# A change to a kernel

A Trainium2 kernel in raw Bass. Each change is traced through the code before it is run; then its result is given, and at the end why.

## The inputs

From the reference program:

~~~python
D_MODEL = 1024
BATCH = 1
SEQ = 256
DEPTH = 1
DEC_BATCH = 1
DEC_SEQ = 1024
PAST_LEN = 256
GRID_W = 64
N_HEADS = 8
HEAD_DIM = 64
V_DIM = 2 * HEAD_DIM
ATTN_WIDTH = N_HEADS * V_DIM
D_HYENA = D_MODEL // 2
HYENA_ORDER = 2
FILTER_EMB = 33
FILTER_HIDDEN = 64
D_FF = 4 * D_MODEL
ROPE_THETA = 10000.0
EPS = 1e-6
Q_BLOCK = 128
DECAY_TARGET = 1e-2
FAST_DECAY_PCT = 0.3
SLOW_DECAY_PCT = 1.5
Q_COLS = N_HEADS * 2 * HEAD_DIM
K_COLS = N_HEADS * 2 * HEAD_DIM
V_COLS = N_HEADS * V_DIM
HY_COLS = 3 * D_HYENA
GATE_COLS = 2 * D_MODEL
IN_COLS = Q_COLS + K_COLS + V_COLS + HY_COLS + GATE_COLS
SPLITS = (Q_COLS, Q_COLS + K_COLS, Q_COLS + K_COLS + V_COLS, Q_COLS + K_COLS + V_COLS + HY_COLS)
kernel_name = "diff_hyena_prefix_dit_step"
~~~

The reference program's inputs, by name, type and shape:

~~~text
x_prompt: float32 [1, 256, 1024]
x_sample: float32 [1, 1024, 1024]
cache_k: float32 [1, 1, 256, 8, 2, 64]
cache_v: float32 [1, 1, 256, 8, 128]
c: float32 [1, 1024]
c_ctx: float32 [1024]
w_ada: float32 [1, 1024, 6144]
b_ada: float32 [1, 6144]
norm1_g: float32 [1, 1024]
norm2_g: float32 [1, 1024]
w_in: float32 [1, 1024, 6656]
lam_q1: float32 [1, 64]
lam_k1: float32 [1, 64]
lam_q2: float32 [1, 64]
lam_k2: float32 [1, 64]
attn_subln_g: float32 [1, 128]
conv_w: float32 [1, 3, 1536]
conv_b: float32 [1, 1536]
filt_w1: float32 [1, 33, 64]
filt_b1: float32 [1, 64]
filt_w2: float32 [1, 64, 64]
filt_b2: float32 [1, 64]
filt_w3: float32 [1, 64, 2048]
filt_freq: float32 [1, 64]
hy_bias: float32 [1, 2, 512]
w_br_attn: float32 [1, 1024, 1024]
w_br_hy: float32 [1, 512, 1024]
w_out: float32 [1, 1024, 1024]
w_up: float32 [1, 1024, 4096]
w_down: float32 [1, 4096, 1024]
final_g: float32 [1024]
~~~

## The kernel

This version passes the check below. Parts that the changes do not touch are left out, as marked.

~~~python
from contextlib import ExitStack, contextmanager
import math
import numpy as np
import concourse.bass as bass
from concourse import mybir
F32 = mybir.dt.float32
F32R = mybir.dt.float32r
ALU = mybir.AluOpType
ACT = mybir.ActivationFunctionType
AX = mybir.AxisListType
P = 128
D = 1024
KD = D // P
CTX, LAT, PAST = 256, 1024, 256
T = CTX + LAT
TT = T // P
SEGS = [(0, CTX), (CTX, LAT)]
# ... lines 18 to 20 left out
HEADS, HD, VD = 8, 64, 128
# ... lines 22 to 33 left out
class Room:
    def __init__(self, nc, name, ctx):
        self.nc, self.name, self.ctx, self.sems = nc, name, ctx, []
    def sb(self, name, shape, dt=F32):
        return self.ctx.enter_context(self.nc.sbuf_tensor(f"{self.name}_{name}", shape, dt))
    def bank(self, name):
        return self.ctx.enter_context(self.nc.psum_tensor(f"{self.name}_{name}", [P, 512], F32))
    def sem(self, name):
        self.sems.append(self.nc.alloc_semaphore(name=f"{self.name}_{name}"))
        return self.sems[-1]
# ... lines 44 to 53 left out
def stage_consts(nc, g):
    LAM_INIT = 0.8 - 0.6 * math.exp(0.0)
    with stage(nc, "cst") as st:
        loaded, cleared, made, sig, done, lam_mm, lam_e = (
            st.sem(n) for n in ("loaded", "cleared", "made", "sig", "done", "lam_mm", "lam_e"))
# ... lines 59 to 91 left out
        def _(dve):
# ... lines 93 to 98 left out
            step(dve.tensor_tensor(g.silu[:], sg[:], raw[:], ALU.mult))
            step(dve.tensor_scalar(g.subln[:], g.subln[:], 1.0 - LAM_INIT, None, ALU.mult))
            dve.wait_ge(lam_mm, 1)
            step(dve.tensor_copy(lam_b[:], bank[:, 0:2 * HD]))
            step(dve.tensor_tensor(lam_p[:].rearrange("p a d -> p (a d)"), lam_b[:], bank[:, 2 * HD:4 * HD], ALU.mult))
            step(dve.tensor_reduce(lam_s[:], lam_p[:], AX.X, ALU.add))
            dve.wait_ge(lam_e, 1)
            step(dve.scalar_tensor_tensor(out=g.neg_lam[:], in0=lam_x[:, 1:2], scalar=-LAM_INIT, in1=lam_x[:, 0:1],
                                          op0=ALU.add, op1=ALU.subtract))
def stage_norm1(nc, g, h_hi, h_lo):
    with stage(nc, "n1") as st:
# ... lines 110 to 115 left out
        w_in, w_used, x_in, mod_mm, mod_done, ab_done = (
            st.sem(n) for n in ("w_in", "w_used", "x_in", "mod_mm", "mod_done", "ab_done"))
        w_ins = [w_in, st.sem("w_in1")]
# ... lines 119 to 138 left out
        def _(dve):
            dve.wait_ge(w_used, FIRST_ADA // NW)
            for s in range(2):
                m = dve.tensor_tensor(g.mod[:, 0:FIRST_ADA, s], pm[:, :, s], g.bada[:, 0:FIRST_ADA], ALU.add)
            m.then_inc(mod_done, 1)
            dve.wait_ge(mod_done, 1)
            for s in range(2):
                m = dve.scalar_tensor_tensor(out=ab[:, 0, :, s], in0=g.mod[:, KD:2 * KD, s], scalar=1.0,
                                             in1=g.n1[:], op0=ALU.add, op1=ALU.mult)
# ... lines 148 to 160 left out
def norm_buffers(st):
# ... lines 162 to 172 left out
    (b.squared, b.summed, b.token_sums, b.var_done, b.std_done, b.rstd_done, b.diag_done, b.spread, b.xn_done,
     b.hf_done, b.hi_done, b.lo_done) = (
        st.sem(n) for n in ("squared", "summed", "token_sums", "var_done", "std_done", "rstd_done", "diag_done",
# ... lines 176 to 184 left out
def norm_sum_dve(dve, g, b):
    for k in range(KD):
# ... lines 187 to 189 left out
        else:
            dve.wait_ge(b.summed, k)
            dve.tensor_tensor(b.acc[:], b.acc[:], b.sq[:, k % 2], ALU.add).then_inc(b.summed, 1)
    dve.wait_ge(b.token_sums, 1)
    dve.tensor_scalar(b.var[:], b.p_sum[:], 1.0 / D, EPS, ALU.mult, ALU.add).then_inc(b.var_done, 1)
# ... lines 195 to 197 left out
    for t in range(TT):
        m = dve.tensor_scalar(b.diag[:, t], g.ident[:], b.rstd[:, t:t + 1], None, ALU.mult)
# ... lines 200 to 203 left out
        mm = pe.matmul(b.p_sum[:, t:t + 1], b.acc[:, t * P:(t + 1) * P], g.ones[:, 0:1], start=True, stop=True)
    mm.then_inc(b.token_sums, 1)
    pe.wait_ge(b.diag_done, 1)
    for c, (at, n) in enumerate(CHUNKS):
# ... lines 208 to 211 left out
def norm_apply_dve(dve, x, b, affine):
    dve.wait_ge(b.spread, 1)
    for k in range(KD):
        if k >= 2:
            dve.wait_ge(b.lo_done, k - 1)
        for c, (at, n) in enumerate(CHUNKS):
            m = dve.tensor_tensor(b.xn[:, k % 2, at:at + n], x[:, k, at:at + n], b.p_r[c][:, 0:n], ALU.mult)
        m.then_inc(b.xn_done, 1)
        dve.wait_ge(b.xn_done, k + 1)
        for s, (at, n) in enumerate(SEGS):
            a, sh = affine(k, s)
            m = dve.tensor_scalar(b.hf[:, k % 2, at:at + n], b.xn[:, k % 2, at:at + n], a, sh, ALU.mult,
                                  ALU.add)
        m.then_inc(b.hf_done, 1)
def split_hi_act(act, b, hi):
    for k in range(KD):
        act.wait_ge(b.hf_done, k + 1)
        act.activation(hi[:, k, :], b.hf[:, k % 2], ACT.Copy).then_inc(b.hi_done, 1)
def split_lo_pool(pool, b, hi, lo):
    for k in range(KD):
        pool.wait_ge(b.hi_done, k + 1)
        pool.tensor_tensor(lo[:, k, :], b.hf[:, k % 2], hi[:, k, :], ALU.subtract).then_inc(b.lo_done, 1)
    pool.wait_ge(b.lo_done, KD)
def products(pe, out, w_hi, w_lo, x_hi, x_lo, first, last):
    pe.matmul(out, w_hi, x_hi, start=first, stop=False)
    pe.matmul(out, w_hi, x_lo, start=False, stop=False)
    return pe.matmul(out, w_lo, x_hi, start=False, stop=last)
def stage_project(nc, g, h_hi, h_lo):
# ... lines 240 to 242 left out
    with stage(nc, "prj") as st:
# ... lines 244 to 251 left out
        raw_in = [st.sem(f"raw_in{s}") for s in range(2)]
        wa_in = [st.sem(f"wa_in{s}") for s in range(2)]
        stored = [st.sem(f"stored{s}") for s in range(2)]
        hi_done, lo_done, chunk_mm, evac, ada_mm, ada_out, fin = (
            st.sem(n) for n in ("hi_done", "lo_done", "chunk_mm", "evac", "ada_mm", "ada_out", "fin"))
# ... lines 257 to 287 left out
        def _(act):
            def split(i, s):
                act.wait_ge(raw_in[s], 16 * i + 16)
                act.activation(w_hi[s][:], raw[s][:], ACT.Copy).then_inc(hi_done, 1)
            for s in range(2):
                split(0, s)
            with act.Fori(1, N // 2) as i:
                for s in range(2):
                    act.wait_ge(chunk_mm, (2 * i + s - 1) * NC)
                    split(i, s)
        @block.gpsimd
        def _(pool):
            with pool.Fori(0, N // 2) as i:
                for s in range(2):
                    pool.wait_ge(hi_done, 2 * i + s + 1)
                    pool.tensor_tensor(w_lo[s][:], raw[s][:], w_hi[s][:], ALU.subtract).then_inc(lo_done, 1)
# ... lines 304 to 328 left out
        def _(dve):
# ... lines 330 to 346 left out
            for s in range(2):
                m = dve.tensor_tensor(g.mod[:, FIRST_ADA:ADA_U, s], mod2[:, :, s], g.bada[:, FIRST_ADA:ADA_U],
                                      ALU.add)
            m.then_inc(fin, 1)
            dve.wait_ge(fin, 1)
def stage_values(nc, g, h_hi, h_lo):
    NB = D // 512
    with stage(nc, "val") as st:
# ... lines 355 to 359 left out
        raw_in = [st.sem(f"raw_in{j}") for j in range(2)]
        stored = [st.sem(f"stored{s}") for s in range(4)]
        hi_done, lo_done, mm_done, evac = (st.sem(n) for n in ("hi_done", "lo_done", "mm_done", "evac"))
# ... lines 363 to 381 left out
        def _(act):
            for n in range(NB):
                if n:
                    act.wait_ge(mm_done, n * TT)
                for j in range(2):
                    act.wait_ge(raw_in[j], 16 * (n + 1))
                    act.activation(w_hi[:, j * 4:j * 4 + 4, :], raw[j][:], ACT.Copy).then_inc(hi_done, 1)
        @block.gpsimd
        def _(pool):
            for n in range(NB * 2):
                pool.wait_ge(hi_done, n + 1)
                j = n % 2
                pool.tensor_tensor(w_lo[:, j * 4:j * 4 + 4, :], raw[j][:], w_hi[:, j * 4:j * 4 + 4, :],
                                   ALU.subtract).then_inc(lo_done, 1)
# ... lines 396 to 409 left out
        @block.vector
        def _(dve):
            for o in range(NB * TT):
                dve.wait_ge(mm_done, o + 1)
                if o >= 4:
                    dve.wait_ge(stored[o % 4], 16 * (o // 4))
                dve.tensor_copy(ob[o % 4][:], bank[o % 4][:]).then_inc(evac, 1)
CTX_Q, LAT_Q = CTX // P, LAT // P
UNITS = CTX_Q + LAT_Q
KEYS = CTX + PAST + LAT
PAIR = 2 * UNITS
TBLOCKS = 4
def unit_keys(u):
    return (0, CTX) if u % UNITS < CTX_Q else (CTX, PAST + LAT)
def key_chunks(n):
    return [(at, min(512, n - at)) for at in range(0, n, 512)]
def block_groups(u):
    nb = unit_keys(u)[1] // P
    return [(at, min(TBLOCKS, nb - at)) for at in range(0, nb, TBLOCKS)]
GROUPS_BEFORE, A_BEFORE, B_BEFORE = [0], [0], [0]
for _u in range(PAIR):
    _n = len(block_groups(_u))
    GROUPS_BEFORE.append(GROUPS_BEFORE[-1] + _n)
    B_BEFORE.append(B_BEFORE[-1] + _n // 2)
    A_BEFORE.append(A_BEFORE[-1] + _n - _n // 2)
PAIR_GROUPS, PAIR_A, PAIR_B = GROUPS_BEFORE[PAIR], A_BEFORE[PAIR], B_BEFORE[PAIR]
SPLIT_AT = 6
def stage_attention(nc, g, o_all, l0_all):
    with stage(nc, "att") as st:
        q_cos, q_sin = st.sb("qcos", [P, T]), st.sb("qsin", [P, LAT])
        k_cos, k_sin = st.sb("kcos", [P, LAT]), st.sb("ksin", [P, LAT])
        q_raw = [st.sb(f"qraw{s}", [P, T]) for s in range(2)]
        q_swp = [st.sb(f"qswp{s}", [P, LAT]) for s in range(2)]
        k_raw = [st.sb(f"kraw{s}", [P, KEYS]) for s in range(2)]
        k_swp = [st.sb(f"kswp{s}", [P, LAT]) for s in range(2)]
        v = [st.sb(f"v{s}", [P, KEYS // P, VD]) for s in range(2)]
        q_hi, q_lo = ([st.sb(f"q{x}{s}", [P, T], F32R) for s in range(2)] for x in ("hi", "lo"))
# ... lines 447 to 453 stand in the diff
        bank_a, bank_b = st.bank("turn_a"), st.bank("turn_b")
        tables_in, q_in, k_in, v_in = st.sem("tables_in"), *([st.sem(f"{n}_in{s}") for s in range(2)] for n in "qkv")
        prep, rotated, ready, split = (st.sem(n) for n in ("prep", "rotated", "ready", "split"))
        qk = [st.sem(f"qk{m}") for m in range(2)]
        maxed = [st.sem(f"maxed{m}") for m in range(2)]
# ... lines 459 to 468 stand in the diff
                sp.dma_start(q_raw[s][:], g.projT[h]).then_inc(q_in[s], 16)
                sp.dma_start(k_raw[s][:, 0:CTX], g.projT[h + HEADS, :, 0:CTX]).then_inc(k_in[s], 16)
                sp.dma_start(k_raw[s][:, CTX:CTX + PAST], g.d["cache_kT"][h]).then_inc(k_in[s], 16)
                sp.dma_start(k_raw[s][:, CTX + PAST:], g.projT[h + HEADS, :, CTX:]).then_inc(k_in[s], 16)
                for b in range(4):
                    dst, src = slice(32 * b, 32 * b + 32), slice(32 * (b ^ 1), 32 * (b ^ 1) + 32)
                    sp.dma_start(q_swp[s][dst], g.projT[h, src, CTX:]).then_inc(q_in[s], 16)
                    sp.dma_start(k_swp[s][dst], g.projT[h + HEADS, src, CTX:]).then_inc(k_in[s], 16)
            def load_v(h, s):
                sp.dma_start(v[s][:, 0:2], g.v_heads[h, :, 0:2]).then_inc(v_in[s], 16)
                sp.dma_start(v[s][:, 2:4], g.d["cache_v"][h]).then_inc(v_in[s], 16)
                sp.dma_start(v[s][:, 4:], g.v_heads[h, :, 2:]).then_inc(v_in[s], 16)
            for t, src in ((q_cos, g.d["q_cos"]), (q_sin, g.d["q_sin"]), (k_cos, g.d["k_cos"]), (k_sin, g.d["k_sin"])):
                sp.dma_start(t[:], src).then_inc(tables_in, 16)
# ... lines 483 to 488 stand in the diff
                    load_qk(2 * i + s, s)
                    sp.wait_ge(pv, (2 * i + s - 1) * UNITS)
# ... lines 491 to 511 stand in the diff
            head(HEADS // 2 - 1, 1)
        @block.tensor
        def _(pe):
# ... lines 515 to 520 stand in the diff
                    pe.wait_ge(exped[m], i * PAIR + u)
                rows = slice(HD * m, HD * m + HD)
                for at, n in key_chunks(nk):
                    keys = slice(key0 + at, key0 + at + n)
                    mm = products(pe, scores[m][:, at:at + n], q_hi[s][rows, col:col + P], q_lo[s][rows, col:col + P],
                                  k_hi[s][rows, keys], k_lo[s][rows, keys], True, True)
                mm.then_inc(qk[m], 1)
            def turn(i, u, r, first):
                at, nb = block_groups(u)[r]
                if r == 0:
                    pe.wait_ge(combined, i * PAIR + u + 1)
                    if not first:
                        pe.wait_ge(moved_a, i * PAIR_A + A_BEFORE[u])
                elif r == 1:
                    if not first:
                        pe.wait_ge(o_out, i * PAIR + u)
                else:
                    pe.wait_ge(moved_a, i * PAIR_A + A_BEFORE[u] + 1)
                bank = bank_b if r == 1 else bank_a
                for b in range(nb):
                    mm = pe.transpose(bank[:, b * P:(b + 1) * P], a[:, (at + b) * P:(at + b + 1) * P], g.ident[:])
                mm.then_inc(turned, 1)
            def values(i, u):
                s = u // UNITS
                nb = unit_keys(u)[1] // P
                if u % UNITS == 0:
                    pe.wait_ge(v_in[s], 48 * (i + 1))
                pe.wait_ge(moved_a, i * PAIR_A + A_BEFORE[u + 1])
                if len(block_groups(u)) > 1:
                    pe.wait_ge(moved_b, i * PAIR_B + B_BEFORE[u + 1])
# ... lines 551 to 576 stand in the diff
            def exp_map(i, u, m, first):
                nk = unit_keys(u)[1]
                act.wait_ge(maxed[m], i * PAIR + u + 1)
                if not first:
                    act.wait_ge(combined, i * PAIR + u)
# ... lines 582 to 597 stand in the diff
            def output(i, u):
                act.wait_ge(pv, i * PAIR + u + 1)
                act.activation(o_all[:, bass.ds(i * PAIR + u, 1), :].rearrange("p u e -> p (u e)"), bank_b[:, 0:VD],
# ... lines 601 to 617 stand in the diff
                        split_head(i + 1, 0, False)
            split_head(0, 0, True)
            body(0, True, False)
# ... lines 621 to 628 stand in the diff
            def row_max(i, u, m, first):
                nk = unit_keys(u)[1]
                dve.wait_ge(qk[m], i * PAIR + u + 1)
                if not first:
                    dve.wait_ge(exped[m], i * PAIR + u)
                dve.tensor_reduce(nmax[:, m:m + 1], scores[m][:, 0:nk], AX.X, ALU.max, negate=True
                                  ).then_inc(maxed[m], 1)
# ... lines 636 to 644 stand in the diff
                c = i * PAIR + u
                for m in range(2):
                    dve.wait_ge(exped[m], c + 1)
                dve.reciprocal(rl1[:], l1[:]).then_inc(small, 1)
                dve.wait_ge(small, 2 * c + 1)
                dve.scalar_tensor_tensor(out=coef[:], in0=l0_all[:, bass.ds(c, 1)], scalar=rl1[:], in1=g.neg_lam[:],
                                         op0=ALU.mult, op1=ALU.mult).then_inc(small, 1)
                dve.wait_ge(small, 2 * c + 2)
                if not first:
                    dve.wait_ge(turned, i * PAIR_GROUPS + GROUPS_BEFORE[u])
                dve.scalar_tensor_tensor(out=a[:, 0:nk], in0=e[1][:, 0:nk], scalar=coef[:], in1=e[0][:, 0:nk],
# ... lines 656 to 671 stand in the diff
    N = HEADS * UNITS
    G = 2
    NG = N // G
    HG = UNITS // G
    with stage(nc, "an") as st:
        sq = st.sb("sq", [P, 2, UNITS, VD])
        ss, e2, var, std, scale = (st.sb(n, [P, N]) for n in ("ss", "e2", "var", "std", "scale"))
        oT = st.sb("oT", [P, 2, T])
        banks = [st.bank(f"t{i}") for i in range(4)]
        squared, summed, small, stdd, scaled, turned, out = (
            st.sem(n) for n in ("squared", "summed", "small", "stdd", "scaled", "turned", "out"))
        stored = [st.sem(f"stored{s}") for s in range(2)]
        block = st.block()
        @block.sync
        def _(sp):
            for h in range(HEADS):
                sp.wait_ge(out, (h + 1) * HG)
                sp.dma_start(g.oT[h], oT[:, h % 2]).then_inc(stored[h % 2], 16)
            for s in range(2):
                sp.wait_ge(stored[s], 16 * HEADS // 2)
        @block.scalar
        def _(act):
            for h in range(HEADS):
                if h >= 2:
                    act.wait_ge(summed, h - 1)
                act.activation(sq[:, h % 2], o_all[:, h * UNITS:(h + 1) * UNITS, :], ACT.Square).then_inc(squared, 1)
            act.wait_ge(small, 2)
            act.activation(std[:], var[:], ACT.Sqrt).then_inc(stdd, 1)
            for n in range(NG):
                h, u = divmod(n, HG)
                act.wait_ge(turned, n + 1)
                if h >= 2 and u == 0:
                    act.wait_ge(stored[h % 2], 16 * (h // 2))
                act.activation(oT[:, h % 2, u * G * P:(u + 1) * G * P], banks[n % 4][:, 0:G * P], ACT.Copy,
                               scale=g.subln[:]).then_inc(out, 1)
        @block.vector
        def _(dve):
            dve.tensor_tensor(e2[:], l0_all[:], l0_all[:], ALU.mult).then_inc(small, 1)
            for h in range(HEADS):
                dve.wait_ge(squared, h + 1)
                dve.tensor_reduce(ss[:, h * UNITS:(h + 1) * UNITS], sq[:, h % 2], AX.X, ALU.add).then_inc(summed, 1)
            dve.wait_ge(small, 1)
            dve.wait_ge(summed, HEADS)
            dve.scalar_tensor_tensor(out=var[:], in0=e2[:], scalar=EPS * VD, in1=ss[:], op0=ALU.mult, op1=ALU.add
# ... lines 716 to 719 left out
            for n in range(N):
                m = dve.tensor_scalar(o_all[:, n], o_all[:, n], scale[:, n:n + 1], VD ** 0.5, ALU.mult, ALU.mult)
# ... lines 722 to 732 left out
LAT_FT, CTX_FT = LAT // P, CTX // P
FTILES = LAT_FT + CTX_FT
HALF_T = [LAT // 2 // P, CTX // 2 // P]
# ... lines 736 to 752 left out
def stage_filters(nc, g):
    N = CTX + LAT
    NB = 4
    UN = filter_units()
    with stage(nc, "flt") as st:
# ... lines 758 to 777 left out
        names = ("loaded mlp_mm mlp hs w3s taps copied mixed split_hi split_lo tab_hi tab_lo spec_mm scaled fix made").split()
        loaded, mlp_mm, mlp, hs, w3s, taps, copied, mixed, split_hi, split_lo, tab_hi, tab_lo, spec_mm, scaled, fix, made = (
            st.sem(x) for x in names)
        raw_in = [st.sem(f"raw_in{s}") for s in range(2)]
        stored = [st.sem(f"stored{s}") for s in range(2)]
# ... lines 783 to 860 left out
        def _(act):
            act.wait_ge(loaded, 16 * LOADS)
            act.activation(w3_hi[:], w3[:], ACT.Copy).then_inc(w3s, 1)
# ... lines 864 to 867 left out
            act.activation(h_hi[:], h[:], ACT.Copy).then_inc(hs, 1)
            def table(m):
# ... lines 870 to 872 left out
                act.activation(t_hi[m % 2][:], raw[m % 2][:], ACT.Copy).then_inc(tab_hi, 1)
            for o in range(2):
                if o:
                    act.wait_ge(spec_mm, len(UN))
                for p in range(PAIRS):
# ... lines 878 to 881 left out
                    for i in range(2):
                        a = act.activation(cb[:, i], bank[2 * i + 1][:], ACT.Copy)
                    a.then_inc(copied, 1)
                    for i, x in enumerate(slots(p)):
                        if i == 0:
                            act.wait_ge(made, k + 1)
                        act.activation(x_hi[:, x], eo[:, i], ACT.Copy).then_inc(split_hi, 1)
# ... lines 889 to 891 left out
        def _(pool):
            pool.wait_ge(w3s, 1)
            pool.tensor_tensor(w3_lo[:], w3[:], w3_hi[:], ALU.subtract).then_inc(w3s, 1)
            pool.wait_ge(hs, 1)
            pool.tensor_tensor(h_lo[:], h[:], h_hi[:], ALU.subtract).then_inc(hs, 1)
            for o in range(2):
                for p in range(PAIRS):
                    for i, x in enumerate(slots(p)):
                        pool.wait_ge(split_hi, o * SLOTS[PAIRS] + SLOTS[p] + i + 1)
                        pool.tensor_tensor(x_lo[:, x], eo[:, i], x_hi[:, x], ALU.subtract).then_inc(split_lo, 1)
                for u in range(len(UN)):
                    m = o * len(UN) + u
                    pool.wait_ge(tab_hi, m + 1)
                    pool.tensor_tensor(t_lo[m % 2][:], raw[m % 2][:], t_hi[m % 2][:], ALU.subtract).then_inc(tab_lo, 1)
        @block.vector
        def _(dve):
            dve.wait_ge(loaded, 16 * LOADS)
            for layer in range(2):
                dve.wait_ge(mlp_mm, layer + 1)
                base = 5 * layer
                for i, (at, m) in enumerate(MLP_CH):
                    a = dve.tensor_scalar(y[:, at:at + m], bank[i][0:HID, 0:m], vec[:, layer:layer + 1], vec[:, 2:3],
                                          ALU.add, ALU.mult)
                a.then_inc(mlp, 1)
                dve.wait_ge(mlp, base + 1)
                dve.tensor_scalar(n[:], y[:], 1 / (2 * math.pi), ROUND, ALU.mult, ALU.add).then_inc(fix, 1)
                dve.wait_ge(fix, 2 * layer + 1)
                dve.tensor_scalar(n[:], n[:], -ROUND, None, ALU.add).then_inc(fix, 1)
                dve.wait_ge(fix, 2 * layer + 2)
                dve.scalar_tensor_tensor(out=y[:], in0=n[:], scalar=-TWO_PI_HI, in1=y[:], op0=ALU.mult, op1=ALU.add
                                         ).then_inc(mlp, 1)
                dve.wait_ge(mlp, base + 2)
                dve.scalar_tensor_tensor(out=y[:], in0=n[:], scalar=-TWO_PI_LO, in1=y[:], op0=ALU.mult, op1=ALU.add
# ... lines 925 to 932 left out
            def pair(o, p):
# ... lines 934 to 938 left out
                for i in range(2):
                    dve.tensor_tensor(t[:, i], bank[2 * i][:], cb[:, i], ALU.add)
                    a = dve.tensor_tensor(t[:, 2 + i], bank[2 * i][:], cb[:, i], ALU.subtract)
# ... lines 942 to 944 left out
                for i in range(2):
                    dst = t if lat else eo
                    dve.tensor_tensor(dst[:, i], t[:, i], decay[:, 2 * p + i], ALU.mult)
                    a = dve.tensor_tensor(dst[:, 2 + i], t[:, 2 + i], decay[:, 2 * p + i], ALU.mult)
                step(a)
                if lat:
                    for i in range(2):
                        dve.tensor_tensor(eo[:, 2 * i], t[:, 2 * i], t[:, 2 * i + 1], ALU.add)
                        a = dve.tensor_tensor(eo[:, 2 * i + 1], t[:, 2 * i], t[:, 2 * i + 1], ALU.subtract)
# ... lines 954 to 960 left out
            for o in range(2):
                for p in range(PAIRS):
                    pair(o, p)
                for u, (j, c) in enumerate(UN):
# ... lines 965 to 968 left out
                    dve.tensor_scalar(ob[m % 2][:], bank[4 + m % NB][:], wf[:, j:j + 1], None, ALU.mult
                                      ).then_inc(scaled, 1)
def stored_columns(mirror, tile):
    first, L, tile = (CTX, LAT, tile) if tile < HALF_T[0] else (0, CTX, tile - HALF_T[0])
    first += mirror * (L // 2)
    return slice(first + tile * P, first + (tile + 1) * P)
def folded_columns(mirror, tile):
    if not mirror:
        return stored_columns(mirror, tile)
    first, L, tile = (CTX, LAT, tile) if tile < HALF_T[0] else (0, CTX, tile - HALF_T[0])
    last = first + L - 1 - tile * P
    return slice(last, last - P if last >= P else None, -1)
def stage_short_conv(nc, g, z):
    NT = 3 * CHT
    PAD = T + 3
    with stage(nc, "sc") as st:
# ... lines 985 to 991 left out
        cached = st.sem("cached")
        cleared, w_in, mid, conv, turned, moved, x1_out = (
            st.sem(x) for x in ("cleared", "w_in", "mid", "conv", "turned", "moved", "x1_out"))
        u_in = [st.sem(f"u_in{s}") for s in range(2)]
        stored = [st.sem(f"stored{s}") for s in range(2)]
        block = st.block()
        AT = [(1, 0, CTX), (CTX + 2, CTX, LAT)]
# ... lines 999 to 1004 left out
        def _(sp):
            sp.dma_start(cw[:], g.d["conv"]).then_inc(w_in, 16)
            sp.dma_start(g.new_k, g.projT[Q_U:Q_U + K_U, :, 0:CTX]).then_inc(cached, 16)
            sp.dma_start(g.new_v, g.v[0:CTX // P]).then_inc(cached, 16)
# ... lines 1009 to 1028 left out
        def _(dve):
# ... lines 1030 to 1033 left out
            for n in range(NT):
# ... lines 1035 to 1039 left out
                for k, (col, tok, m) in enumerate(AT):
                    a = dve.tensor_scalar(acc[s][:, tok:tok + m], u[s][:, col:col + m], cw[:, n, 1:2], cw[:, n, 3:4],
                                          ALU.mult, ALU.add)
                a.then_inc(mid, 1)
                dve.wait_ge(mid, 2 * n + 1)
                for k, (col, tok, m) in enumerate(AT):
                    a = dve.scalar_tensor_tensor(out=acc[s][:, tok:tok + m], in0=u[s][:, col - 1:col - 1 + m],
                                                 scalar=cw[:, n, 0:1], in1=acc[s][:, tok:tok + m], op0=ALU.mult,
                                                 op1=ALU.add)
                a.then_inc(mid, 1)
                dve.wait_ge(mid, 2 * n + 2)
                for k, (col, tok, m) in enumerate(AT):
                    for at, to in ((0, slice(tok, tok + m // 2)),
                                   (m // 2, slice(tok + m - 1, tok + m // 2 - 1, -1))):
                        a = dve.scalar_tensor_tensor(out=dst[:, to], in0=u[s][:, col + 1 + at:col + 1 + at + m // 2],
                                                     scalar=cw[:, n, 2:3],
                                                     in1=acc[s][:, tok + at:tok + at + m // 2], op0=ALU.mult,
                                                     op1=ALU.add)
# ... lines 1058 to 1071 left out
        def _(act):
            for n, (src, mirror, tile) in enumerate(JOBS):
                act.wait_ge(turned, n + 1)
                dst = x1[:, mirror, tile] if src else z[mirror][:, tile]
                act.activation(dst, bank[n % 4][:], ACT.Copy).then_inc(moved, 1)
# ... lines 1077 to 1097 left out
def stage_hyena(nc, g, z):
    with stage(nc, "hy") as st:
# ... lines 1100 to 1112 left out
        (bias_in, runs, tab_hi, tab_lo, folded, fold_hi, fold_lo, fwd_read, g_ready, g_hi, g_lo, biased, p_copied,
         q_read, zdone, step_sem) = (st.sem(x) for x in names)
        raw_in = [st.sem(f"raw_in{s}") for s in range(2)]
        spec_in = [st.sem(f"spec_in{s}") for s in range(2)]
        gate_in = [st.sem(f"gate_in{s}") for s in range(2)]
# ... lines 1118 to 1195 left out
        def _(act):
            def table(m):
# ... lines 1198 to 1200 left out
                act.activation(t_hi[m % 2][:], raw[m % 2][:], ACT.Copy).then_inc(tab_hi, 1)
            def split_fold(n):
                act.wait_ge(folded, n + 1)
                act.activation(e_hi[:, n % HT], scr[n % 2][:, 0], ACT.Copy).then_inc(fold_hi, 1)
                act.activation(o_hi[:, n % HT], scr[n % 2][:, 1], ACT.Copy).then_inc(fold_hi, 1)
# ... lines 1206 to 1209 left out
            for o in range(2):
                for j in range(FTILES):
# ... lines 1212 to 1215 left out
                    act.activation(gc_hi[:, j], scr[n % 2][:, 0], ACT.Copy).then_inc(g_hi, 1)
                    act.activation(gs_hi[:, j], scr[n % 2][:, 2], ACT.Copy).then_inc(g_hi, 1)
                for i in range(HT):
# ... lines 1219 to 1224 left out
                    act.activation(p_sb[n % 2][:], bank[4 + 2 * (n % 2)][:], ACT.Copy).then_inc(p_copied, 1)
# ... lines 1226 to 1230 left out
        def _(pool):
            def table(m):
                pool.wait_ge(tab_hi, m + 1)
                pool.tensor_tensor(t_lo[m % 2][:], raw[m % 2][:], t_hi[m % 2][:], ALU.subtract).then_inc(tab_lo, 1)
            def split_fold(n):
                pool.wait_ge(fold_hi, 2 * n + 2)
                pool.tensor_tensor(e_lo[:, n % HT], scr[n % 2][:, 0], e_hi[:, n % HT], ALU.subtract)
                pool.tensor_tensor(o_lo[:, n % HT], scr[n % 2][:, 1], o_hi[:, n % HT], ALU.subtract
# ... lines 1239 to 1244 left out
            for o in range(2):
                for j in range(FTILES):
# ... lines 1247 to 1250 left out
                    pool.tensor_tensor(gc_lo[:, j], scr[n % 2][:, 0], gc_hi[:, j], ALU.subtract).then_inc(g_lo, 1)
                    pool.tensor_tensor(gs_lo[:, j], scr[n % 2][:, 2], gs_hi[:, j], ALU.subtract).then_inc(g_lo, 1)
                pool.wait_ge(g_lo, 2 * (o + 1) * FTILES)
                for i in range(HT):
# ... lines 1255 to 1257 left out
                    for h in range(2):
                        m = pool.tensor_tensor(scr[n % 2][:, 2 + h], z[h][:, i], bias[:, o], ALU.mult)
# ... lines 1260 to 1267 left out
        def _(dve):
# ... lines 1269 to 1273 left out
            def fold(n):
# ... lines 1275 to 1277 left out
                dve.tensor_tensor(scr[n % 2][:, 0], z[0][:, i], z[1][:, i], ALU.add)
                dve.tensor_tensor(scr[n % 2][:, 1], z[0][:, i], z[1][:, i], ALU.subtract).then_inc(folded, 1)
# ... lines 1280 to 1282 left out
            for o in range(2):
                for j in range(FTILES):
# ... lines 1285 to 1290 left out
                    dve.tensor_tensor(w[:, 0], c[:], sp_[:, 0], ALU.mult)
                    dve.tensor_tensor(w[:, 1], s[:], sp_[:, 1], ALU.mult)
                    dve.tensor_tensor(w[:, 2], s[:], sp_[:, spectra(j) - 1 if spectra(j) == SPEC else 0], ALU.mult)
                    dve.tensor_tensor(w[:, 3], c[:], sp_[:, 1], ALU.mult).then_inc(fwd_read, 1)
                    dve.wait_ge(fwd_read, n + 1)
                    dve.tensor_tensor(w[:, 0], w[:, 0], w[:, 1], ALU.subtract)
                    dve.tensor_tensor(w[:, 2], w[:, 2], w[:, 3], ALU.add).then_inc(g_ready, 1)
                for i in range(HT):
# ... lines 1299 to 1304 left out
                    dve.tensor_tensor(z[0][:, i], p_sb[n % 2][:], q[:], ALU.add)
                    dve.tensor_tensor(z[1][:, i], p_sb[n % 2][:], q[:], ALU.subtract).then_inc(q_read, 1)
                    dve.wait_ge(q_read, n + 1)
                    for h in range(2):
                        a = dve.tensor_tensor(z[h][:, i], z[h][:, i], scr[n % 2][:, 2 + h], ALU.add)
                    if o == 0:
                        step(a)
                        for h in range(2):
                            a = dve.tensor_tensor(z[h][:, i], z[h][:, i], gate[i % 2][:, h], ALU.mult)
# ... lines 1314 to 1317 left out
def stage_hyena_out(nc, g, z):
    JOBS = [(m, tile) for m in range(2) for tile in range(HT)]
    with stage(nc, "ho") as st:
# ... lines 1321 to 1323 left out
        x_in, turned, gated, stored = (st.sem(x) for x in ("x_in", "turned", "gated", "stored"))
# ... lines 1325 to 1340 left out
        def _(dve):
            dve.wait_ge(x_in, 16)
            for n, (m, tile) in enumerate(JOBS):
                dve.wait_ge(turned, n + 1)
                cols = folded_columns(m, tile)
                dve.tensor_tensor(o[:, :, cols], bank[n % 4][:].rearrange("p (c t) -> p c t", c=CHT),
                                  x2[:, :, stored_columns(m, tile)], ALU.mult).then_inc(gated, 1)
GATE1, SHIFT2, SCALE2, GATE2 = (n * KD for n in (2, 3, 4, 5))
SEG_OF = [0, 1, 1]
def stage_merge(nc, g):
    K = HEADS + CHT
    with stage(nc, "mg") as st:
# ... lines 1353 to 1359 left out
        raw_in, o_in, gate_in, stored = ([st.sem(f"{n}{s}") for s in range(2)] for n in
                                         ("raw_in", "o_in", "gate_in", "stored"))
        hi_done, lo_done, o_h, o_l, sig, mm, gated, summed = (
            st.sem(x) for x in ("hi_done", "lo_done", "oh_h", "oh_l", "sig", "mm", "gated", "summed"))
# ... lines 1364 to 1392 left out
        def _(act):
            def weights(n):
# ... lines 1395 to 1398 left out
                act.activation(w_hi[s][:], raw[s][:], ACT.Copy).then_inc(hi_done, 1)
# ... lines 1400 to 1405 left out
            for k in range(K):
                act.wait_ge(o_in[k % 2], 16 * (k // 2 + 1))
                act.activation(o_hi[:, k], o_raw[k % 2][:], ACT.Copy).then_inc(o_h, 1)
# ... lines 1409 to 1414 left out
        def _(pool):
            def weights(n):
                pool.wait_ge(hi_done, n + 1)
                pool.tensor_tensor(w_lo[n % 2][:], raw[n % 2][:], w_hi[n % 2][:], ALU.subtract).then_inc(lo_done, 1)
            weights(0)
            weights(1)
            for n in range(KD):
                for c, (at, m) in enumerate(CHUNKS):
                    pool.wait_ge(gated, n * NC + c + 1)
                    gt = gate[n % 2]
                    pool.tensor_tensor(gt[:, 0, at:at + m], gt[:, 0, at:at + m], gt[:, 1, at:at + m], ALU.add
# ... lines 1426 to 1443 left out
        def _(dve):
            for k in range(K):
                dve.wait_ge(o_h, k + 1)
                dve.tensor_tensor(o_lo[:, k], o_raw[k % 2][:], o_hi[:, k], ALU.subtract).then_inc(o_l, 1)
            for n in range(KD):
                dve.wait_ge(sig, n + 1)
                for c, (at, m) in enumerate(CHUNKS):
                    dve.wait_ge(mm, n * NC + c + 1)
                    for h in range(2):
                        part = gate[n % 2][:, h, at:at + m]
                        a = dve.tensor_tensor(part, part, bank[h][c][:, 0:m], ALU.mult)
                    a.then_inc(gated, 1)
def stage_out(nc, g, x1):
    with stage(nc, "ou") as st:
# ... lines 1458 to 1463 left out
        raw_in, m_in = ([st.sem(f"{n}{s}") for s in range(2)] for n in ("raw_in", "m_in"))
        x_in, hi_done, lo_done, m_h, m_l, mm, added = (
            st.sem(x) for x in ("x_in", "hi_done", "lo_done", "m_h", "m_l", "mm", "added"))
# ... lines 1467 to 1480 left out
        def _(act):
            def weights(n):
# ... lines 1483 to 1486 left out
                act.activation(w_hi[s][:], raw[s][:], ACT.Copy).then_inc(hi_done, 1)
            weights(0)
            for k in range(KD):
                act.wait_ge(m_in[k % 2], 16 * (k // 2 + 1))
                act.activation(m_hi[:, k], m_raw[k % 2][:], ACT.Copy).then_inc(m_h, 1)
# ... lines 1492 to 1494 left out
        def _(pool):
            for n in range(KD):
                pool.wait_ge(hi_done, n + 1)
                pool.tensor_tensor(w_lo[n % 2][:], raw[n % 2][:], w_hi[n % 2][:], ALU.subtract).then_inc(lo_done, 1)
# ... lines 1499 to 1514 left out
        def _(dve):
            for k in range(KD):
                dve.wait_ge(m_h, k + 1)
                dve.tensor_tensor(m_lo[:, k], m_raw[k % 2][:], m_hi[:, k], ALU.subtract).then_inc(m_l, 1)
            dve.wait_ge(x_in, 16)
            for n in range(KD):
                for c, (at, m) in enumerate(CHUNKS):
                    o = n * NC + c
                    dve.wait_ge(mm, o + 1)
                    dve.scalar_tensor_tensor(out=x1[:, n, at:at + m], in0=bank[o % BANKS][:, 0:m],
                                             scalar=g.mod[:, GATE1 + n, SEG_OF[c]:SEG_OF[c] + 1],
                                             in1=x1[:, n, at:at + m], op0=ALU.mult, op1=ALU.add).then_inc(added, 1)
            dve.wait_ge(added, KD * NC)
def stage_norm2(nc, g, x1, h_hi, h_lo):
    with stage(nc, "n2") as st:
        a = st.sb("a", [P, KD, 2])
        a_done = st.sem("a_done")
# ... lines 1532 to 1537 left out
        def _(dve):
            for s in range(2):
                m = dve.scalar_tensor_tensor(out=a[:, :, s], in0=g.mod[:, SCALE2:SCALE2 + KD, s], scalar=1.0,
                                             in1=g.n2[:], op0=ALU.add, op1=ALU.mult)
# ... lines 1542 to 1552 left out
def stage_mlp(nc, g, x1, h_hi, h_lo):
# ... lines 1554 to 1563 left out
    with stage(nc, "ml") as st:
# ... lines 1565 to 1571 left out
        raw_in = [st.sem(f"raw_in{s}") for s in range(2)]
        hi_done, lo_done, mm, relu, squared, u_h, u_l, added = (
            st.sem(x) for x in ("hi_done", "lo_done", "mm", "relu", "squared", "u_h", "u_l", "added"))
# ... lines 1575 to 1586 left out
        def _(act):
            def weights(i, k, first):
# ... lines 1589 to 1592 left out
                elif not first:
                    act.wait_ge(mm, (i - 1) * OUTS + outs_after(U + k - 2))
                act.activation(w_hi[kk % 2][:], raw[kk % 2][:], ACT.Copy).then_inc(hi_done, 1)
            def group(i, first, last):
                for k in range(U):
                    if not (last and k == U - 1):
                        weights(i, k + 1, first)
                    if k >= UP_U:
                        continue
                    for c, (at, m) in enumerate(CHUNKS):
# ... lines 1603 to 1608 left out
                        act.activation(u_hi[:, k, at:at + m], sq[o % 2][:, 0:m], ACT.Copy).then_inc(u_h, 1)
# ... lines 1610 to 1615 left out
        def _(pool):
            def weights(i, k):
                pool.wait_ge(hi_done, i * U + k + 1)
                pool.tensor_tensor(w_lo[k % 2][:], raw[k % 2][:], w_hi[k % 2][:], ALU.subtract).then_inc(lo_done, 1)
            def group(i, last):
                for k in range(U):
# ... lines 1622 to 1625 left out
                    for c, (at, m) in enumerate(CHUNKS):
                        o = k * NC + c
                        pool.wait_ge(u_h, i * UP_O + o + 1)
                        pool.tensor_tensor(u_lo[:, k, at:at + m], sq[o % 2][:, 0:m], u_hi[:, k, at:at + m],
                                           ALU.subtract).then_inc(u_l, 1)
# ... lines 1631 to 1689 left out
def stage_final(nc, g, x1):
    with stage(nc, "fi") as st:
        nrm = norm_buffers(st)
        scaled, stored = st.sem("scaled"), st.sem("stored")
# ... lines 1694 to 1787 left out
def rope_tables():
# ... lines 1789 to 1793 left out
    cos, sin = np.cos(both), np.sin(both)
    cos, sin = np.concatenate([cos] * 4), np.concatenate([-sin, sin, -sin, sin])
    q_cos = np.concatenate([np.ones((P, CTX)), cos], axis=1) * HD ** -0.5
# ... lines 1797 to 1912 left out
~~~

## The check

Each version is built for the chip and then run in the instruction-level simulator with its race detector on. The run must end, and the outputs must be finite and agree with the reference within bounds. A version can fail by a data race, a semaphore race, a deadlock, NaN or inf, wrong values, a read of memory that it has not written, or a refusal by the build. The simulator fills memory that was never written with NaN and refuses most reads of bytes that still belong to an earlier tile. The race detector takes semaphore waits and drains, with what follows from them, as order. Queue order serves between TensorE's matmuls and transposes, except in the row-tile case below; on another engine it does not order a compute instruction's write after an earlier compute instruction's read, whatever the distance. It also counts as data races, when nothing orders them, two engines on one PSUM bank and 32-partition quadrant, reads included; two matmuls from different row tiles of one tiling mode into one bank and quadrant; and two Pool instructions in which different Q7 cores both read or both write the same 16 partitions, the cores being counted from each operand's start partition. A wait on an engine's compute instruction covers its earlier compute instructions. Most reads of SBUF or PSUM bytes last written under another tensor's name are refused, padding included.

## Change 1, to the kernel above

~~~diff
--- before.py
+++ after.py
@@ -447,7 +447,7 @@
         k_hi, k_lo = ([st.sb(f"k{x}{s}", [P, KEYS], F32R) for s in range(2)] for x in ("hi", "lo"))
         e = [st.sb(f"e{m}", [P, PAST + LAT]) for m in range(2)]
         a = st.sb("a", [P, PAST + LAT])
-        aT = st.sb("aT", [P, (PAST + LAT) // P, P])
+        aT = [st.sb(f"aT{s}", [P, (PAST + LAT) // P, P]) for s in range(2)]
         nmax = st.sb("nmax", [P, 2])
         l1, rl1, coef = (st.sb(n, [P, 1]) for n in ("l1", "rl1", "coef"))
         scores = [st.ctx.enter_context(nc.psum_tensor(f"att_s{m}", [P, 3 * 512], F32)) for m in range(2)]
@@ -459,10 +459,13 @@
         exped = [st.sem(f"exped{m}") for m in range(2)]
         small, combined, turned, moved_a, moved_b, pv, o_out = (
             st.sem(n) for n in ("small", "combined", "turned", "moved_a", "moved_b", "pv", "o_out"))
+        prep_q, q0_split = st.sem("prep_q"), st.sem("q0_split")
         block = st.block()
         PREP = 2
         Q_DMAS = 5
         K_DMAS = 7
+        def before(i, u, n):
+            return (i, u - n) if u >= n else (i - 1, PAIR + u - n)
         @block.sync
         def _(sp):
             def load_qk(h, s):
@@ -483,6 +486,7 @@
             for s in range(2):
                 load_qk(s, s)
                 load_v(s, s)
+            sp.wait_ge(q0_split, 1)
             with sp.Fori(1, HEADS // 2) as i:
                 for s in range(2):
                     sp.wait_ge(ready, 2 * i + s - 1)
@@ -491,21 +495,24 @@
                     load_v(2 * i + s, s)
         @block.gpsimd
         def _(pool):
-            def head(i, s):
+            def head(i, s, shared=False):
                 done = (2 * i + s) * PREP
                 parts = ((q_raw[s][:], q_raw[s][:, CTX:], q_cos, q_swp[s], q_sin, q_in[s], Q_DMAS),
                          (k_raw[s][:, CTX + PAST:], k_raw[s][:, CTX + PAST:], k_cos, k_swp[s], k_sin, k_in[s], K_DMAS))
                 for j, (full, lat, cos, swp, sin, came, dmas) in enumerate(parts):
+                    if shared and j == 0:
+                        continue
                     pool.wait_ge(came, 16 * dmas * (i + 1))
                     pool.tensor_tensor(full, full, cos[:], ALU.mult)
-                    pool.tensor_tensor(swp[:], swp[:], sin[:], ALU.mult).then_inc(prep, 1)
+                    pool.tensor_tensor(swp[:], swp[:], sin[:], ALU.mult).then_inc(prep, 1 + shared)
                     pool.wait_ge(prep, done + j + 1)
                     pool.tensor_tensor(lat, lat, swp[:], ALU.add).then_inc(rotated, 1)
                 pool.wait_ge(split, 2 * (2 * i + s) + 2)
-                pool.tensor_tensor(q_lo[s][:], q_raw[s][:], q_hi[s][:], ALU.subtract)
+                if not shared:
+                    pool.tensor_tensor(q_lo[s][:], q_raw[s][:], q_hi[s][:], ALU.subtract)
                 pool.tensor_tensor(k_lo[s][:], k_raw[s][:], k_hi[s][:], ALU.subtract).then_inc(ready, 1)
             pool.wait_ge(tables_in, 64)
-            head(0, 0)
+            head(0, 0, True)
             with pool.Fori(0, HEADS // 2 - 1) as i:
                 head(i, 1)
                 head(i + 1, 0)
@@ -515,6 +522,8 @@
             def qk_map(i, u, m, first):
                 s, col = u // UNITS, (u % UNITS) * P
                 key0, nk = unit_keys(u)
+                if m == 0 and first:
+                    pe.wait_ge(q0_split, 1)
                 if m == 0 and u % UNITS == 0:
                     pe.wait_ge(ready, 2 * i + s + 1)
                 if not first:
@@ -551,26 +560,25 @@
                 elif not (isinstance(i, int) and i == 0 and u == 0):
                     pe.wait_ge(o_out, i * PAIR + u)
                 for b in range(nb):
-                    mm = pe.matmul(bank_b[:, 0:VD], aT[:, b], v[s][:, unit_keys(u)[0] // P + b], start=(b == 0),
+                    mm = pe.matmul(bank_b[:, 0:VD], aT[u % 2][:, b], v[s][:, unit_keys(u)[0] // P + b], start=(b == 0),
                                    stop=(b == nb - 1))
                 mm.then_inc(pv, 1)
-            def back(i, u, r0, r1):
-                for r in range(r0, min(r1, len(block_groups(u)))):
+            def turns(i, u):
+                for r in range(len(block_groups(u))):
                     turn(i, u, r, isinstance(i, int) and i == 0 and u == 0)
             def body(i, peeled):
                 for u in range(PAIR):
-                    j, w = (i, u - 1) if u else (i - 1, PAIR - 1)
-                    qk_map(i, u, 0, peeled and u == 0)
-                    if not (peeled and u == 0):
-                        back(j, w, 0, 1)
-                    qk_map(i, u, 1, peeled and u == 0)
-                    if not (peeled and u == 0):
-                        back(j, w, 1, 3)
-                        values(j, w)
+                    for m in range(2):
+                        qk_map(i, u, m, peeled and u == 0)
+                    if not (peeled and u < 2):
+                        values(*before(i, u, 2))
+                    if not (peeled and u < 1):
+                        turns(*before(i, u, 1))
             body(0, True)
             with pe.Fori(1, HEADS // 2) as i:
                 body(i, False)
-            back(HEADS // 2 - 1, PAIR - 1, 0, 3)
+            values(HEADS // 2 - 1, PAIR - 2)
+            turns(HEADS // 2 - 1, PAIR - 1)
             values(HEADS // 2 - 1, PAIR - 1)
         @block.scalar
         def _(act):
@@ -582,16 +590,16 @@
                 l = l0_all[:, bass.ds(i * PAIR + u, 1)] if m == 0 else l1[:]
                 act.activation(e[m][:, 0:nk], scores[m][:, 0:nk], ACT.Exp, bias=nmax[:, m:m + 1],
                                accum_out=l).then_inc(exped[m], 1)
-            def move(i, u, r, first):
+            def move(i, u, r):
                 at, nb = block_groups(u)[r]
                 act.wait_ge(turned, i * PAIR_GROUPS + GROUPS_BEFORE[u] + r + 1)
-                if r == 0 and not first:
-                    act.wait_ge(pv, i * PAIR + u)
-                act.activation(aT[:, at:at + nb], bank_a[:, 0:nb * P], ACT.Copy).then_inc(moved_a, 1)
+                if r == 0 and not (isinstance(i, int) and i == 0 and u < 2):
+                    act.wait_ge(pv, i * PAIR + u - 1)
+                act.activation(aT[u % 2][:, at:at + nb], bank_a[:, 0:nb * P], ACT.Copy).then_inc(moved_a, 1)
             def split_head(i, s, first):
                 if not first:
                     act.wait_ge(qk[1], (2 * i + s - 1) * UNITS)
-                act.wait_ge(rotated, 2 * (2 * i + s) + 1)
+                act.wait_ge(rotated, 2 * (2 * i + s) + (2 if first and s == 0 else 1))
                 act.activation(q_hi[s][:], q_raw[s][:], ACT.Copy).then_inc(split, 1)
                 act.wait_ge(rotated, 2 * (2 * i + s) + 2)
                 act.activation(k_hi[s][:], k_raw[s][:], ACT.Copy).then_inc(split, 1)
@@ -601,17 +609,14 @@
                                ACT.Copy).then_inc(o_out, 1)
             def body(i, peeled, last):
                 for u in range(PAIR):
-                    j, w = (i, u - 1) if u else (i - 1, PAIR - 1)
-                    start = peeled and u == 0
-                    second = peeled and u == 1
-                    if not start:
-                        move(j, w, 0, second)
-                    exp_map(i, u, 0, start)
-                    if not start and len(block_groups(w)) > 2:
-                        move(j, w, 2, second)
-                    exp_map(i, u, 1, start)
-                    if not start:
-                        output(j, w)
+                    exp_map(i, u, 0, peeled and u == 0)
+                    if not (peeled and u < 2):
+                        output(*before(i, u, 2))
+                    if not (peeled and u < 1):
+                        move(*before(i, u, 1), 0)
+                    exp_map(i, u, 1, peeled and u == 0)
+                    if not (peeled and u < 1) and len(block_groups(before(0, u, 1)[1])) > 2:
+                        move(*before(i, u, 1), 2)
                     if u == SPLIT_AT:
                         split_head(i, 1, peeled)
                     if u == UNITS + SPLIT_AT and not last:
@@ -621,8 +626,9 @@
             with act.Fori(1, HEADS // 2 - 1) as i:
                 body(i, False, False)
             body(HEADS // 2 - 1, False, True)
+            output(HEADS // 2 - 1, PAIR - 2)
             for r in (0, 2):
-                move(HEADS // 2 - 1, PAIR - 1, r, False)
+                move(HEADS // 2 - 1, PAIR - 1, r)
             output(HEADS // 2 - 1, PAIR - 1)
         @block.vector
         def _(dve):
@@ -636,9 +642,9 @@
             def move(i, u):
                 at, nb = block_groups(u)[1]
                 dve.wait_ge(turned, i * PAIR_GROUPS + GROUPS_BEFORE[u] + 2)
-                if not (isinstance(i, int) and i == 0 and u == 0):
-                    dve.wait_ge(pv, i * PAIR + u)
-                dve.tensor_copy(aT[:, at:at + nb].rearrange("p b q -> p (b q)"), bank_b[:, 0:nb * P]
+                if not (isinstance(i, int) and i == 0 and u < 2):
+                    dve.wait_ge(pv, i * PAIR + u - 1)
+                dve.tensor_copy(aT[u % 2][:, at:at + nb].rearrange("p b q -> p (b q)"), bank_b[:, 0:nb * P]
                                 ).then_inc(moved_b, 1)
             def combine(i, u, first):
                 nk = unit_keys(u)[1]
@@ -656,16 +662,24 @@
                                          op0=ALU.mult, op1=ALU.add).then_inc(combined, 1)
             def body(i, peeled):
                 for u in range(PAIR):
-                    j, w = (i, u - 1) if u else (i - 1, PAIR - 1)
-                    start = peeled and u == 0
-                    row_max(i, u, 0, start)
-                    row_max(i, u, 1, start)
-                    if not start and len(block_groups(w)) > 1:
-                        move(j, w)
-                    combine(i, u, start)
+                    if not (peeled and u < 1):
+                        combine(*before(i, u, 1), peeled and u == 1)
+                    for m in range(2):
+                        row_max(i, u, m, peeled and u == 0)
+                    if not (peeled and u < 1) and len(block_groups(before(0, u, 1)[1])) > 1:
+                        move(*before(i, u, 1))
+            dve.wait_ge(tables_in, 64)
+            dve.wait_ge(q_in[0], 16 * Q_DMAS)
+            dve.tensor_tensor(q_raw[0][:], q_raw[0][:], q_cos[:], ALU.mult)
+            dve.tensor_tensor(q_swp[0][:], q_swp[0][:], q_sin[:], ALU.mult).then_inc(prep_q, 1)
+            dve.wait_ge(prep_q, 1)
+            dve.tensor_tensor(q_raw[0][:, CTX:], q_raw[0][:, CTX:], q_swp[0][:], ALU.add).then_inc(rotated, 1)
+            dve.wait_ge(split, 1)
+            dve.tensor_tensor(q_lo[0][:], q_raw[0][:], q_hi[0][:], ALU.subtract).then_inc(q0_split, 1)
             body(0, True)
             with dve.Fori(1, HEADS // 2) as i:
                 body(i, False)
+            combine(HEADS // 2 - 1, PAIR - 1, False)
             move(HEADS // 2 - 1, PAIR - 1)
             dve.wait_ge(o_out, HEADS * UNITS)
 def stage_attn_norm(nc, g, o_all, l0_all):
~~~

### Trace

1. Hunks in order.
 - `aT` becomes two tiles of [128,10,128] fp32, +5120 bytes per partition.
 - New semaphores `prep_q` and `q0_split`; `before(i,u,n)` steps back n units, wrapping into pair i-1.
 - SP waits `q0_split` ahead of its loop.
 - Pool `head(0,0,True)` skips the q part and q_lo, and its k part adds 2 to `prep`.
 - PE waits `q0_split` at the first unit. `values` reads `aT[u % 2]`. The body becomes qk0, qk1, values(u-2), turns(u-1).
 - ACT `move` uses `aT[u % 2]` and waits `pv` one lower. The first split waits `rotated` 2. The body becomes exp0, output(u-2), move 0 of u-1, exp1, move 2 of u-1. A tail is added.
 - DVE `move` changes likewise. The body becomes combine(u-1), row_max of u, move(u-1). A prologue does head 0's q; a tail combine is added.

2. Space. The printed attention tiles after the change: tables 17408, q_raw 10240, q_swp 8192, k_raw 12288, k_swp 8192, v 12288, q_hi/lo 20480, k_hi/lo 24576, e 10240, a 5120, aT 10240, total 139264 bytes plus small ones. `o_all` (80 x 128 x 4 = 40960) and `l0_all` (320) bring it near 180544, against about 212992 usable. The rest of `g` is partly unprinted, but growth is only 5 KiB. PSUM stays 3+3+1+1 = 8 banks.

3. Head 0, semaphore `prep`. With `shared`, j=0 is skipped; at j=1 `then_inc(prep, 1 + shared)` gives 2, and `pool.wait_ge(prep, done + j + 1)` asks 0+1+1 = 2. Head (0,1) has done = 2, increments to 3 and 4, and waits 3 and 4. Counts agree. The Trainium skill describes compute semaphores as stepping by 1, so could a step of 2 be refused? Its raw Bass wording elsewhere is only that they can step by 1; no printed line shows a refusal. A small doubt remains.

4. Head 0, `rotated`. DVE adds 1 after q, Pool adds 1 after k, in either order. Could ACT take Pool's increment for q? Its first wait is `(2 if first and s == 0 else 1)`, so it needs 2, hence both. Could Pool supply a third increment early? Pool first waits `split` >= 2, which ACT posts only after `rotated` 2. The count cannot be met by a wrong pair.

5. Head 0, data. DVE waits tables 64 and `q_in[0]` 80 (5 DMAs), multiplies q_raw and q_swp, then waits `prep_q` 1 on the later instruction, covering both. It adds, waits `split` 1 (q_hi written by ACT), and writes q_lo, incrementing `q0_split`. The F32R output of a subtract is of the same sort as `dve.tensor_tensor(o_lo[:, k], ...)` in another stage, with SBUF operands; legal for DVE. PE's first qk waits both `q0_split` 1 and `ready` 1, so q_lo and k_lo exist. Reloading q_raw[0] and q_swp[0]: SP has `q0_split` and `ready` 1. Pool's later q_lo[0] write follows DVE's through SP and `q_in`. Pool touches k meanwhile; shared tables are only read.

6. Unit structure: PAIR 20; units 0, 1, 10, 11 have 256 keys and one group; others have ten blocks in groups 4, 4, 2 (r0, r2 in bank_a via ACT, r1 in bank_b via DVE). Parity `u % 2` survives wrapping because PAIR is even.

7. `aT` reuse. ACT and DVE move(u) must follow values(u-2). The wait is `pv` >= i*20+u-1, counting units through u-2. For (0,0) and (0,1) it is skipped and each slot is new. For (0,2): pv >= 1, values(0). For (i,0) with i=1: pv >= 19, units 0 to 18. values(u) waits `moved_a` A_BEFORE[u+1] and `moved_b` B_BEFORE[u+1], so all its blocks are written. Single-group units read blocks 0 and 1 only.

8. bank_b. PE order is values(u-2), turns(u-1), values(u-1). turn r1 of u-1 waits `o_out` >= c(u-1), meaning output(u-2) has read the bank. DVE move(u-1) follows `turned`; values(u-1) waits `moved_b`. A one-group unit instead takes the printed `elif`, `o_out` >= c, covering output of the previous unit. At (0,1): o_out >= 1. ACT's output and DVE's move therefore never meet in that bank.

9. bank_a and `a`. r0 waits `moved_a` A_BEFORE[u], r2 one more. combine(u) waits `turned` GROUPS_BEFORE[u], so earlier transposes have read `a`; r0 waits `combined` c+1.

10. e, l1, nmax, scores. exp(u) waits `combined` >= c, so combine(u-1) has read e and l1. row_max waits `exped[m]` >= c. qk waits `exped[m]` >= c. coef and rl1 rewrites follow the chain combined, exp, exped. The two adjacent qk maps use different row tiles but write scores[0] and scores[1], separate banks.

11. Does the new order lock up? Trip u: DVE combine(u-1) needs exp(u-1) and turns(u-2), both from trip u-1. row_max(u) needs qk(u), which PE issues first. exp(u,0) then runs. values(u-2) needs moves finished in trip u-1; output(u-2) follows. turn r0 of u-1 needs only combine; ACT move 0 frees r2; r1 needs output(u-2), already queued ahead of move 0. exp(u,1) needs row_max(u,1), which precedes DVE move(u-1). No cycle.

12. Trip u=0 of pair 1: values(0,18), turns(0,19). Tail: PE values 18, turns 19, values 19; ACT output 18, moves 0 and 2, output 19; DVE combine 19, move 19. r1 of 19 needs o_out >= 79, given by output 18. The counts reach 80.

13. v and q/k reloads. SP for i=1, s=1 asks pv >= 20; values(0,19) comes at u=1 of pair 1, needing nothing newer. load_qk(4,0) follows, before ACT's split at u=16. load_qk(3,1) waits pv >= 10, met near u=11 of pair 0, before the split at u=6 of pair 1. split_head's `qk[1]` thresholds 20i and 20i+10 still cover the slot's last readers, qk0 being issued first and already consumed by exp.

14. No fault followed through. The riskiest new access is the ACT/DVE write of `aT[u % 2]`, closed by `act.wait_ge(pv, i * PAIR + u - 1)` and its DVE twin; the next is q_lo[0], closed by `q0_split`. The step of 2 on `prep` is the residual build doubt. The forecast is that the version passes.

Verdict before the run: it passes the check (chance of passing: 86 in 100).

### Result

The version passed the check.

## Why change 1 passed

A near version failed with a data race:

~~~text
RaceCondition: Single-core race (core 0)
WRITE(att_qraw0) without proper synchronization with prior op READ(att_qraw0) which is DVE instruction #740, but this WRITE is only synchronized with DVE instructions through #739. The current op is SDMA packets on HWDGE queue of SP (qSPDynamicHW) engines 0,1,2,3,4,5,6,7,8,9,10,11,12,13,14,15 (#417 on engine 0).
Prior Instruction I-9274 : DVE TensorTensor wait:S[att_split]>=1 out=[dt.float32r@att_qlo0_set:[[1280, 128], [1, 1280]]] in=[dt.float32@att_qraw0_set:[[1280, 128], [1, 1280]], dt.float32r@att_qhi0_set:[[1280, 128], [1, 1280]]] op=AluOpType.subtract  update:S[att_q0_split]++1
[cut]
~~~

From that version to this one:

~~~diff
--- before.py
+++ after.py
@@ -487,4 +487,5 @@
                 load_qk(s, s)
                 load_v(s, s)
+            sp.wait_ge(q0_split, 1)
             with sp.Fori(1, HEADS // 2) as i:
                 for s in range(2):
~~~

The reload of `q_raw[0]` is where the near version broke. Before the change, Pool's `q_lo` subtract preceded the `k_lo` instruction that increments `ready`, so SP's `ready` wait of 1 covered every reader of `q_raw[0]` before `load_qk(2, 0)`.

The change moves head 0's `q_lo` subtract to DVE. Pool's `ready` still needs `split` to reach 2. That proves ACT has made `q_hi[0]` and `k_hi[0]`, and with them DVE's add that posts `rotated`, but says nothing of DVE's subtract, which starts after only `split` 1. The added `sp.wait_ge(q0_split, 1)` covers that subtract before SP issues the reload.

The near version lacks only that line. Its message names the pair: the DVE subtract reading `att_qraw0`, with update `q0_split`, and an SP-queue write synchronized through DVE #739 while the read is #740. #739 fits the final add into `q_raw[0]`, known to SP through `rotated`, ACT and Pool; the message does not say which instruction #739 is, so this is likely only.

The deciding rule is the message's, and the check states it: a DMA's write must be ordered after a compute instruction's earlier read of the same bytes by a wait or a drain, or by what follows from them. The Trainium skill's architecture page agrees that engines synchronize only through semaphores.

The trace in hindsight. The forecast was right. Step 5 decided it: "Reloading q_raw[0] and q_swp[0]: SP has `q0_split` and `ready` 1" names the very reload and the wait that the near version lacked. Step 14 ranked the `aT` slots first and tied `q0_split` to q_lo[0]; the run that failed shows the `q_raw[0]` reload as the place where the wait was needed. The pass settles step 3's doubt for the build and simulator: an increment of 2 on `prep` was accepted. On a chip this is not run. Two steps leaned on left-out lines: step 2 on the unprinted rest of `g` for the space, and step 5 on the unprinted declaration of `o_lo` for the F32R subtract on DVE; the pass bears both out.

To carry over. When one reader of a reloaded buffer moves to another engine, check that the reload still waits on that reader; a counter posted by the old engine may cover only the others.
